# A change to a kernel

A Trainium2 kernel in raw Bass. Each change is traced through the code before it is run; then its result is given, and at the end why.

## The inputs

From the reference program:

~~~python
D_MODEL = 1024
BATCH = 1
SEQ = 256
DEPTH = 2
N_HEADS = 16
HEAD_DIM = D_MODEL // N_HEADS
N_KV_GROUPS = 4
HEADS_PER_GROUP = N_HEADS // N_KV_GROUPS
N_BRANCH = 3
CMP_LEN = 32
CMP_STRIDE = 16
CMP_HIDDEN = 4 * HEAD_DIM
SLC_LEN = 64
SLC_TOP_N = 16
WINDOW = 512
Q_BLOCK = 64
D_FF = 2816
CONV_WIDTH = 3
RMS_EPS = 1e-6
NEG_INF = -1e30
FORCE_SCORE = 1e30
GRID_W = 64
CTX_LEN = 256
N_MIXERS = 3
Q_BLOCK_2 = 128
ROPE_BASE = 10000.0
NORM_EPS = 1e-6
DIFF_DH = 64
DIFF_HEADS = D_MODEL // (2 * DIFF_DH)
GQA_DH = 128
GQA_HEADS = D_MODEL // GQA_DH
GQA_KV_HEADS = max(GQA_HEADS // 4, 1)
GQA_GROUP = GQA_HEADS // GQA_KV_HEADS
GLA_HEADS = 4
GLA_DK = D_MODEL // 2
GLA_DV = D_MODEL
GLA_DK_H = GLA_DK // GLA_HEADS
GLA_DV_H = GLA_DV // GLA_HEADS
GLA_GATE_RANK = 16
GLA_TAU = 16.0
GLA_CHUNK = 64
FFN_HIDDEN = ((8 * D_MODEL // 3 + 255) // 256) * 256
N_A = len(range(0, DEPTH, N_MIXERS))
N_B = len(range(1, DEPTH, N_MIXERS))
N_C = len(range(2, DEPTH, N_MIXERS))
def setup_inputs(seed=0):
    out = dict(first_inputs(seed))
    for name, value in second_inputs(seed + 1).items():
        if name != "x":
            out[name + "_2"] = value
    return out
def setup_inputs(seed=0):
    import zlib
    import numpy as np
    out = dict(_drawn_inputs(seed))
    spreads = {}
    factors = {'ada_b': 2.814,
     'kv_norm_g': 3.07,
     'kv_ada_b': 8.0,
     'cmp_pos': 3.199,
     'ada_b_2': 5.0,
     'norm1_g_2': 8.0,
     'norm2_g_2': 8.0,
     'diff_q_norm_2': 8.0,
     'diff_k_norm_2': 8.0,
     'diff_lambda_q1_2': 64.0,
     'diff_lambda_k1_2': 64.0,
     'diff_lambda_q2_2': 8.0,
     'diff_lambda_k2_2': 8.0,
     'diff_subln_2': 8.0,
     'gqa_q_norm_2': 8.0,
     'gqa_k_norm_2': 8.0}
    for name, (base, spread) in spreads.items():
        noise = np.random.default_rng([zlib.crc32(name.encode()), seed]).standard_normal(out[name].shape)
        drawn = base * np.exp(spread * noise) if base else spread * noise
        out[name] = jnp.asarray(drawn.astype(out[name].dtype))
    for name, factor in factors.items():
        out[name] = (out[name] * factor).astype(out[name].dtype)
    return out
~~~

## The kernel

This version passes the check below. Parts that the changes do not touch are left out, as marked.

~~~python
from contextlib import ExitStack, contextmanager
import concourse.bass as bass
import numpy as np
from concourse import mybir
F32 = mybir.dt.float32
F32R = mybir.dt.float32r
ALU = mybir.AluOpType
ACT = mybir.ActivationFunctionType
AX_X = mybir.AxisListType.X
P = 128
D = 1024
KC = D // P
# ... lines 13 to 24 left out
CMP_LEN, CMP_STRIDE = 32, 16
N_CMP = (SEQ - CMP_LEN) // CMP_STRIDE + 1
NB = GROUPS * N_CMP
MASKED = -1e30
GELU_SCALE = (2.0 / np.pi) ** 0.5
GRID_W = 64
LAMBDA_INIT = 0.2
# ... lines 32 to 38 stand in the diff
        self.marks = {}
        self.now = {}
    def done(self, ins, sem, label=None, by=1):
        ins.then_inc(sem, by)
# ... lines 43 to 48 left out
def trace(nc, t, io, out, stop):
    ctx = ExitStack()
    with ctx:
# ... lines 52 to 68 left out
        cols = sb("cols", [P, 512])
# ... lines 70 to 78 left out
        bank_all = ctx.enter_context(nc.psum_tensor("bank", [P, 8, 512], F32))
        bank = [bank_all[:, i, :] for i in range(8)]
# ... lines 81 to 85 left out
        lo_done = sem("lo_done")
# ... lines 87 to 89 left out
        ada_sum = sem("ada_sum")
        ada_col = sem("ada_col")
# ... lines 92 to 109 left out
        col_at = {}
# ... lines 111 to 131 left out
        def rv(v):
            return v if v < CMP_AT else v + 1
        def made_by_dve(m):
            return [v for s in subs if s["dv"] for v in range(s["v"], s["v"] + s["nvec"]) if rv(v) < m]
# ... lines 136 to 143 left out
        def acc_base(v):
            return 8 * len(made_by_dve(rv(v)))
        def mv(s, j):
            return VECS.index(s["v0"] + j)
        def bias_col(p):
            v = VECS[p]
            if v < 9:
                return col_at["ada_b"] + v * KC
            if v < 11:
                return col_at["kv_ada_b"] + (v - 9) * KC
            if v < 20:
                return col_at["ada_b"] + (v - 2) * KC
            return col_at["ada_b_2"] + (v - 20) * KC
        def ada_src(p):
            v = VECS[p]
            if v < 9:
                return io["ada_w"][0], v
            if v < 11:
                return io["kv_ada_w"], v - 9
            if v < 20:
                return io["ada_w"][1], v - 11
            return io["ada_w_2"][(v - 20) // 6], (v - 20) % 6
        def norm_col(layer, sub, which):
            return col_at["norm_g"] + ((layer * 3 + sub) * 2 + which) * KC
        plan = [("prologue",)]
        N = dict(unit=0, vec=2, chunk=0, bstep=0, silu=0, step=[0, 0, 0])
        def add(kind, w_in, w_out, T, nvec, v0, g_pre, g_post, weight, steps, parts, bsteps, Td=None):
            hb, slots = (2048, 0) if len(subs) in (4, 5, 6) else (0, 0 if (Td or T) == 512 else 2048)
            s = dict(n=len(subs), kind=kind, Td=Td or T, hb=hb, slots=slots, A=1 if len(subs) == 4 else 0, xb=0 if T == 256 and len(subs) not in (3, 4) else 4, cs=(1, 0) if kind == "diff" else (0, 1),
                     ks=[3, 4, 5, 6, 7, 0, 1, 2] if kind == "diff" else list(range(KC)), w_in=w_in, w_out=w_out, T=T, v=N["vec"], nvec=nvec, v0=v0, dv=len(subs) in (0, 2, 4, 6), u=N["unit"], c=N["chunk"],
                     b=N["bstep"], sc=N["silu"], sb=list(N["step"]), g_pre=g_pre, g_post=g_post, weight=weight,
                     post=g_post is not None, units=steps * parts, bsteps=bsteps)
            N["unit"] += steps * parts + bsteps
            N["vec"] += nvec
            N["chunk"] += 2 * steps if kind in ("ffn", "conv") else 0
            N["bstep"] += bsteps
            if kind == "ffn":
                N["silu"] += 2 * steps
            for q in range(parts if kind in ("ffn", "conv") else 0):
                N["step"][q] += steps
            subs.append(s)
        subs = []
        half, one = 0.5, 1.0
        add("ffn", io["ffn_w_in"][0, 0], io["ffn_w_out"][0, 0], 256, 5, 0, norm_col(0, 0, 0), norm_col(0, 0, 1), half, 11, 2, 11)
        add("conv", io["a_w_in"][0], io["a_w_out"][0], 256, 2, 3, norm_col(0, 1, 0), norm_col(0, 1, 1), one, 4, 3, 4)
# ... lines 189 to 198 stand in the diff
        def x_mark(si, tt):
            prev = si - 1
            while prev >= 0 and (not subs[prev]["bsteps"] or tt >= subs[prev]["Td"] // P):
                prev -= 1
            return None if prev < 0 else (f"s{prev}", "x", tt, 1)
        n_units = subs[-1]["u"] + subs[-1]["units"] + subs[-1]["bsteps"]
# ... lines 205 to 208 left out
        def for_b(eng, s, f):
            if s["bsteps"] == FC // 2 and not s["dv"]:
# ... lines 211 to 217 left out
            else:
                for j in range(s["bsteps"]):
                    f(j, None)
# ... lines 221 to 227 stand in the diff
        nsa_slots = []
        for J in range(len(nsa_jobs) + 7):
            if 0 <= J - 2 < len(nsa_jobs):
                nsa_slots += [("t", J - 2, kt) for kt in range((nsa_jobs[J - 2][3] + P - 1) // P)]
# ... lines 232 to 238 stand in the diff
            return 2.0 ** (-8.0 * (g * R + r + 1) / HEADS)
        flat_gate = gate_b[:, :, :].rearrange("p c d -> p (c d)")
        flat_diag = diag[:, :, :].rearrange("p h d -> p (h d)")
        flat_ada = ada[:, :, :].rearrange("p s n -> p (s n)")
        flat_astat = astat[:, :, :, :].rearrange("p b k r -> p (b k r)")
        class Wide:
            def __init__(w, s):
# ... lines 246 to 248 left out
                w.rope = io["rope64"] if w.diff else io["rope128"]
# ... lines 250 to 283 left out
        def gate_bank(s, h):
            return bank[h if s["kind"] in ("nsa", "gqa") else 4 + h if s["kind"] == "conv" else 6 + h]
# ... lines 286 to 317 left out
        def h_at(buf, s, k, tt, n=1):
# ... lines 319 to 363 left out
        def _(sp):
            def load_unit(u, src, k, i=None, per=0, n=None):
                s = u % RING
                if u >= RING or i is not None:
                    sp.wait_ge(lo_done, u - RING + 1 + (0 if i is None else i * per))
                dst = stage[:, s, 0:k * (n or UNIT // k)].rearrange("p (k n) -> p k n", k=k)
                sp.dma_start(dst, src).then_inc(w_landed[s], 16)
            def load_vec(v, src, j, half, i=None):
                for q in (2 * half, 2 * half + 1):
# ... lines 373 to 376 left out
                    if n >= ADA_RING or i is not None:
                        back = ring_free(n - ADA_RING + (0 if i is None else VEC_UNITS))
                        per = 8 if back[0] is acc_s else VEC_UNITS
                        sp.wait_ge(back[0], back[1] if i is None else back[1] - per + i * per)
                    c0 = j * D if i is None else i * D + j * D
                    a = src[q * 2 * P:(q + 1) * 2 * P, bass.ds(c0, D)].rearrange("(k p) n -> p k n", p=P)
                    sp.dma_start(ada[:, s, :].rearrange("p (k n) -> p k n", k=2), a).then_inc(ada_landed[s], 16)
            def col_unit(w, c0):
                return w[:, bass.ds(c0, WCOL)].rearrange("(k p) n -> p k n", p=P)
            def row_unit(w, r0):
                return w[bass.ds(r0, 2 * P), :].rearrange("(k p) n -> p k n", p=P)
# ... lines 388 to 398 left out
            sp.dma_start(xs[:, 0:2, :], io["x"][0].rearrange("(t p) d -> p t d", p=P)).then_inc(x_landed, 16)
            load_vec(0, *ada_src(0), 0)
            for k in range(RING):
                load_unit(k, subs[0]["w_in"][:, k % 2 * FF + k // 2 * WCOL:k % 2 * FF + (k // 2 + 1) * WCOL].rearrange("(k p) n -> p k n", p=P), KC)
            load_vec(0, *ada_src(0), 1)
            load_vec(1, *ada_src(1), 0)
            load_vec(1, *ada_src(1), 1)
            def load_cmp(kv):
                for q in range(2):
                    n = CMP_AT * VEC_UNITS + 2 * kv + q
                    sp.wait_ge(*ring_free(n - ADA_RING))
                    src = io["cmp_w1"][kv][q * D:(q + 1) * D, :].rearrange("(c p) h -> p c h", p=P)
                    sp.dma_start(ada[:, n % ADA_RING, :].rearrange("p (c h) -> p c h", c=KC), src).then_inc(ada_landed[n % ADA_RING], 16)
            cmp_late = []
            def load_tables(s):
                w = Wide(s)
                prev = subs[s["n"] - 1]
                sp.wait_ge(pe_s, t.at((f"s{prev['n']}", "gate", prev["Td"] // 256 - 1, 1)))
# ... lines 417 to 419 left out
                for k in range(2):
                    src = io[w.norms[k]][0].partition_broadcast(P).unsqueeze(1).broadcast_to([P, w.hh, w.dh])
                    sp.dma_start(flat_diag[:, 512 + k * 256:768 + k * 256].rearrange("p (h d) -> p h d", d=w.dh),
                                 src).then_inc(tables_landed, 16)
                if w.diff:
                    for k, name in enumerate(("q1", "k1", "q2", "k2")):
                        sp.dma_start(lam_in[:, k, :], io[f"diff_lambda_{name}_2"][0].partition_broadcast(P)).then_inc(lam_landed, 16)
            def b_units(s, u):
                def one_unit(j, i):
                    r0 = j * 2 * P if i is None else i * (RING * 2 * P) + j * 2 * P
                    load_unit(u + j, row_unit(s["w_out"], r0), 2, i, RING)
                    if s["dv"] and s["nvec"] == 5 and j == 1:
                        load_vec(s["v"] + 3, *ada_src(s["v"] + 3), 1)
                    if s["dv"] and s["nvec"] == 5 and j in (6, 10):
                        load_vec(s["v"] + 4, *ada_src(s["v"] + 4), j // 10)
                for_b(sp, s, one_unit)
# ... lines 436 to 442 stand in the diff
                            c1 = FF + k * WCOL if i is None else i * (3 * WCOL) + (FF + k * WCOL)
                            if i is not None or u + 2 * k >= RING:
                                load_unit(u + 2 * k, col_unit(s["w_in"], c0), KC, i, 6)
                            if i is not None or u + 2 * k + 1 >= RING:
                                load_unit(u + 2 * k + 1, col_unit(s["w_in"], c1), KC, i, 6)
# ... lines 448 to 453 stand in the diff
                        load_unit(u + 2 * k, col_unit(s["w_in"], k * WCOL), KC)
                        load_unit(u + 2 * k + 1, col_unit(s["w_in"], FF + k * WCOL), KC)
                        if s["nvec"] == 5 and k == 9:
                            load_vec(s["v"] + 3, *ada_src(s["v"] + 3), 0)
                    b_units(s, u + 22)
                elif s["kind"] == "conv":
                    sp.dma_start(w2[:, :, :], io["cmp_w2"].rearrange("k (h p) d -> p (k h) d", p=P)).then_inc(late_landed, 16)
                    sp.dma_start(xs[:, 2:4, :], io["ctx_2"][0].rearrange("(t p) d -> p t d", p=P)).then_inc(late_landed, 16)
                    halves = {2: (0, 0), 3: (0, 1), 6: (1, 0), 9: (1, 1)}
                    for n in range(12):
                        load_unit(u, col_unit(s["w_in"], (1, 2, 0)[n % 3] * D + n // 3 * WCOL), KC)
                        u += 1
                        if n in halves:
                            vi, half = halves[n]
                            load_vec(s["v"] + vi, *ada_src(s["v"] + vi), half)
                    b_units(s, u)
                elif s["kind"] in ("kv", "nsa", "diff", "gqa"):
                    if s["kind"] in ("diff", "gqa"):
                        load_tables(s)
                    for k in range(s["units"]):
                        if s["kind"] == "nsa" and k == 4:
# ... lines 475 to 482 left out
                    if s["kind"] == "nsa":
                        for k in range(s["nvec"]):
                            for half in range(2):
                                load_vec(s["v"] + k, *ada_src(s["v"] + k), half)
            for tt in range(2):
                sp.wait_ge(dve_s, t.at(x_mark(len(subs), tt)))
# ... lines 489 to 491 left out
        def _(pool):
# ... lines 493 to 537 left out
            def nsa_pool(tag):
                for i, (g_, tt, br, nk) in enumerate(nsa_jobs):
# ... lines 540 to 543 left out
                    if br == 0:
                        pool.wait_ge(pool_s, t.at((tag, "add", c - 1)))
                    t.done(g.tensor_tensor(o_sum[k % 2], o_sum[k % 2], o_add[c % 2], ALU.add), pool_s, (tag, "add", c))
# ... lines 547 to 558 left out
        def _(act):
            a = nc.scalar
            def split(n, i=None, per=0):
                if i is None and n >= n_units:
                    return
                s = n % RING
                k = 0 if i is None else i * per
                act.wait_ge(w_landed[s], 16 * (n // RING + 1) + (0 if i is None else i * (16 * per // RING)))
                if n >= RING or i is not None:
                    act.wait_ge(w_used, n - RING + 1 + k)
                a.copy(w_hi[:, s, :], stage[:, s, :]).then_inc(hi_done, 1)
            def mid_split(s, j, i=None, first=False):
                T = s["Td"]
# ... lines 572 to 590 left out
                a.copy(h_hi[:, o + slot * 2 * T:o + (slot + 1) * 2 * T], mid[:, bass.ds(c, 2 * T)]).then_inc(mhi_done, 1)
# ... lines 592 to 682 left out
            def gate(s, tag, c):
                for h in range(2):
                    act.wait_ge(pe_s, t.at((tag, "gate", c, h)))
                    t.done(a.copy(gate_b[:, c, h * 512:(h + 1) * 512], gate_bank(s, h)[:, :]), act_s, (tag, "gateb", c, h))
# ... lines 687 to 747 left out
            def wide_act(s, tag):
# ... lines 749 to 752 left out
                for n in range(s["units"] + 1):
# ... lines 754 to 778 left out
                    if 0 <= i < w.nk:
                        act.wait_ge(pe_s, t.at((tag, "ut", i)))
                        for c in range(2):
                            k = w.tiles(i) * P
                            if w.diff and i == 0 and c == 0:
                                act.wait_ge(*ring_free(rv(s["v"] - 1) * VEC_UNITS + 3))
# ... lines 785 to 847 left out
            act.wait_ge(dve_s, t.at("cols"))
# ... lines 849 to 853 left out
            for si, s in enumerate(subs):
# ... lines 855 to 860 left out
                T = s["T"]
                if s["kind"] == "ffn":
                    def step(j, i=None):
                        per = 6
# ... lines 865 to 897 left out
                def turn_over(j, i):
                    if i is not None or j + 1 < s["bsteps"]:
                        mid_split(s, j + 1, i)
                    if i is not None or j + AHEAD < s["bsteps"]:
                        split(s["u"] + s["units"] + j + AHEAD, i, RING)
                    if j == 0 and i is None and s["kind"] in ("nsa", "gqa"):
                        gate(s, tag, 0)
                    if j == 1 and i is None and early_half(nxt):
                        first_half(s, nxt)
                nxt = subs[si + 1] if si + 1 < len(subs) else None
                table(ACT.Sqrt)
                for_b(act, s, turn_over)
            boundary(subs[-1], None)
        @block.vector
        def _(dve):
            v = nc.vector
            def split(n, i=None, per=0):
                if i is None and n >= n_units:
                    return
                s = n % RING
                dve.wait_ge(hi_done, n + 1 + (0 if i is None else i * per))
                v.tensor_tensor(w_lo[:, s, :], stage[:, s, :], w_hi[:, s, :].bitcast(F32), ALU.subtract).then_inc(lo_done, 1)
            def mid_split(s, j, i=None):
                T = s["Td"]
# ... lines 922 to 926 left out
                v.tensor_tensor(h_lo[:, r], mid[:, bass.ds(c, 2 * T)], h_hi[:, r].bitcast(F32), ALU.subtract).then_inc(mlo_done, 1)
            def vec_row(vi, i=None, z=4):
                dve.wait_ge(ada_used, ring_free(rv(vi) * VEC_UNITS + 3)[1] + (0 if i is None else i * VEC_UNITS))
                v.tensor_copy(ada_row[:, :], bank[z][:, :]).then_inc(ada_rowed, 1)
            def vec_col(vi, i=None, z=5, o=0):
                dve.wait_ge(ada_sum, rv(vi) + 1 + (0 if i is None else i))
                src = bank[z][:, o:o + 16].rearrange("p (c s h) -> p s h c", c=4, s=2)
                for st in range(2):
                    if i is None:
                        dst, b = modv[:, vi, 8 * st:8 * st + 8], cols[:, bias_col(vi):bias_col(vi) + 8]
                    else:
                        flat = modv[:, :, :].rearrange("p v c -> p (v c)")
                        dst = flat[:, bass.ds(i * 16 + (vi * 16 + 8 * st), 8)]
                        b = cols[:, bass.ds(i * 8 + bias_col(vi), 8)]
                    ins = v.tensor_tensor(dst.rearrange("p (h c) -> p h c", h=2), src[:, st], b.rearrange("p (h c) -> p h c", h=2), ALU.add)
                ins.then_inc(ada_col, 1)
            def acc_ops(vi, ks, i=None):
                b = 0 if VECS[vi] < 20 else 1
                for kk in ks:
                    q, k = kk // 2, kk % 2
                    n = rv(vi) * VEC_UNITS + q
# ... lines 948 to 950 left out
                    if kk == 0:
                        dve.wait_ge(ada_sum, rv(vi) + (0 if i is None else i))
                        ins = v.tensor_scalar(acc, w, cond[:, b, kk, 0:1], None, ALU.mult)
                    else:
                        dve.wait_ge(acc_s, acc_base(vi) + kk + (0 if i is None else i * 8))
                        ins = v.scalar_tensor_tensor(out=acc, in0=w, scalar=cond[:, b, kk, 0:1], in1=acc, op0=ALU.mult, op1=ALU.add)
                    ins.then_inc(acc_s, 1)
            def acc_col(vi, z, i=None):
                dve.wait_ge(ada_sum, rv(vi) + (1 if i is None else i))
                src = bank[z][:, 0:32].rearrange("p (c j) -> p c j", j=4)[:, :, 0]
                if i is None:
# ... lines 962 to 968 stand in the diff
                for st in range(s["T"] // 256):
                    g = cols[:, s["g_pre"]:s["g_pre"] + 8]
                    t.done(v.scalar_tensor_tensor(out=modc[:, s["A"], 8 * st:8 * st + 8], in0=modv[:, mv(s, 1), 8 * st:8 * st + 8],
                                                  scalar=1.0, in1=g, op0=ALU.add, op1=ALU.mult), dve_s, (tag, "A", st))
            def mean(kind, tt, src, mark):
                dve.wait_ge(act_s, t.at(src))
                t.done(v.tensor_scalar(st(kind, tt, 2), st(kind, tt, 0), 1.0 / D, EPS, ALU.mult, ALU.add), dve_s, mark)
            def inverse(kind, tt, src, mark):
                dve.wait_ge(act_s, t.at(src))
                t.done(v.reciprocal(st(kind, tt, 4), st(kind, tt, 3)), dve_s, mark)
                dve.wait_ge(dve_s, t.at(mark))
            def y_update(s, tt):
# ... lines 981 to 995 left out
                for h in range(2):
                    x = xs[:, tt, h * 512:(h + 1) * 512]
                    dve.wait_ge(dve_s, t.at((tag, "upd", tt, h)))
                    if s["post"]:
                        t.done(v.scalar_tensor_tensor(out=x, in0=upd(h), scalar=st(0, tt, 4), in1=x, op0=ALU.mult, op1=ALU.add),
                               dve_s, (tag, "x", tt, h))
                    else:
                        t.done(v.tensor_tensor(x, upd(h), x, ALU.add), dve_s, (tag, "x", tt, h))
# ... lines 1004 to 1012 left out
            def affine(s, k, tt, src_tag):
                tag = f"s{s['n']}"
                dve.wait_ge(pe_s, t.at((src_tag, "tr", tt, k // 4)))
                if s["A"]:
                    if tt:
                        dve.wait_ge(pool_s, t.at((tag, "lo", group_of(s, k, 0), 0)))
                    else:
                        dve.wait_ge(pool_s, t.at((src_tag, "lo", group_of(subs[s["n"] - 1], k, 0), 0)))
                        dve.wait_ge(pool_s, t.at((src_tag, "lo", group_of(subs[s["n"] - 1], k, 1), 1)))
                t.done(v.tensor_scalar(h32(s, k, tt), xt(s, tt, k), modc[:, s["A"], k:k + 1], modv[:, mv(s, 0), k:k + 1], ALU.mult, ALU.add),
# ... lines 1023 to 1037 left out
            def boundary(prev, s):
# ... lines 1039 to 1045 left out
                one = [lambda k=k, tt=tt: affine(s, k, tt, tag) for tt in range(2) for k in range(KC)]
# ... lines 1047 to 1065 left out
            def gate(s, tag, st):
                if st == 0:
                    dve.wait_ge(ada_col, rv(mv(s, 2)) + 1)
                gv = modv[:, mv(s, 2), 8 * st:8 * st + 8]
                if s["post"]:
                    t.done(v.scalar_tensor_tensor(out=modc[:, 2, 8 * st:8 * st + 8], in0=gv, scalar=s["weight"],
                                                  in1=cols[:, s["g_post"]:s["g_post"] + 8], op0=ALU.mult, op1=ALU.mult), dve_s, (tag, "G", st))
                    gv = modc[:, 2, 8 * st:8 * st + 8]
                    dve.wait_ge(dve_s, t.at((tag, "G", st)))
                for h in range(2):
                    if st:
                        dve.wait_ge(pe_s, t.at((tag, "gate", st - 1, h)))
                    for k in range(4):
                        ins = v.tensor_scalar(diag[:, h, k * P:(k + 1) * P], ident[:, :], gv[:, 4 * h + k:4 * h + k + 1], None, ALU.mult)
                    t.done(ins, dve_s, (tag, "diag", st, h))
            def kv_dve(s, tag):
# ... lines 1082 to 1095 left out
                for kv in range(2):
                    for c in range(16):
                        dve.wait_ge(dve_s, t.at((tag, "ev", kv, 1)))
                        src = kc2[:, kv, :, 2 * c:2 * c + CMP_STRIDE * (N_CMP - 1) + 1:CMP_STRIDE]
# ... lines 1100 to 1113 left out
                v.scalar_tensor_tensor(out=gT, in0=hx2, scalar=1.0, in1=hx, op0=ALU.add, op1=ALU.mult).then_inc(ada_col, 1)
            def nsa_dve(s, tag):
# ... lines 1116 to 1128 left out
                for J in range(len(jobs) + 8):
                    if 0 <= J - 4 < len(jobs):
# ... lines 1131 to 1140 left out
                        else:
                            dst = o_add[c % 2]
                            if c >= 2:
                                dve.wait_ge(pool_s, t.at((tag, "add", c - 2)))
# ... lines 1145 to 1194 left out
            def wide_dve(s, tag):
# ... lines 1196 to 1198 left out
                dve.wait_ge(tables_landed, 64 if w.diff or subs[0]["kind"] == "gqa" else 128)
# ... lines 1200 to 1263 left out
            def diff_dve(s, tag, w):
# ... lines 1265 to 1268 left out
                for J in range(len(jobs) + 1):
# ... lines 1270 to 1278 left out
                    if 0 <= J - 1:
# ... lines 1280 to 1288 left out
                        t.done(v.scalar_tensor_tensor(out=p0, in0=p1, scalar=astat[:, b, 4, 0:1], in1=p0, op0=ALU.mult, op1=ALU.add), dve_s, (tag, "p", i))
                    if J >= 8 and J % 4 == 0:
                        osum((J - 8) // 4)
                gate(s, tag, 0)
                osum(7)
                dve.wait_ge(dve_s, t.at((tag, "osum", 7)))
                t.done(v.tensor_scalar(ada_row[:, 32:64], ada_row[:, 0:32], 1.0 / P, EPS, ALU.mult, ALU.add), dve_s, (tag, "omean"))
# ... lines 1296 to 1302 left out
                gate(s, tag, 1)
# ... lines 1304 to 1326 left out
            t.done(v.tensor_copy(cols[:, 0:ncol], bank[0][:, 0:ncol]), dve_s, "cols")
            for tt in range(2):
                x_norm(subs[0], tt)
            split(0)
            split(1)
            for vi in range(2):
                vec_row(vi)
                vec_col(vi)
            for si, s in enumerate(subs):
                tag = f"s{si}"
                if s["A"] == 0:
                    if not early_half(s):
                        mod_in(s, tag)
# ... lines 1340 to 1345 stand in the diff
                        split(u + 2 * j + 2, i, 6)
                        split(u + 2 * j + 3, i, 6)
                        if j == 10 and T == 512:
                            gate(s, tag, 1)
                        for q in range(2):
# ... lines 1351 to 1357 left out
                            v.tensor_tensor(mid[:, bass.ds(o, T)], silu_t[:, q, 0:T], bank[2 + q][:, 0:T], ALU.mult).then_inc(mid_done, 1)
                    def block3(j0, i):
                        for j in range(3):
                            step(j, i)
                            if s["dv"]:
                                if j == 0 and i is not None:
                                    acc_col(s["v"], 5, i)
# ... lines 1365 to 1368 left out
                        if has_vec(s, i) and not s["dv"]:
                            vec_col(s["v"], i)
                    for_steps(dve, s, block3)
                    for j in (9, 10):
                        if j == 10:
                            gate(s, tag, 0)
# ... lines 1375 to 1377 left out
                        if s["dv"] and j == 9:
                            acc_col(s["v"] + 2, 5)
                        if s["nvec"] == 5:
                            acc_ops(s["v"] + 3, range(0, 4) if j == 9 else range(4, 6))
                elif s["kind"] == "conv":
# ... lines 1383 to 1395 stand in the diff
                            k = 2 * j + q
                            cs, vp = silu_t[:, q, 0:256], conv_t[:, q, 0:258]
                            y1, y2 = silu_t[:, q, 256:512], silu_t[:, q, 0:256]
                            L = lambda x: (tag, x, k)
# ... lines 1400 to 1410 left out
                            w = lambda m: cols[:, w0 + m * KC + k:w0 + m * KC + k + 1]
                            t.done(v.tensor_scalar(y1, vp[:, 0:256], w(0), None, ALU.mult), dve_s, L("y0"))
                            dve.wait_ge(dve_s, t.at(L("y0")))
                            t.done(v.scalar_tensor_tensor(out=y2, in0=vp[:, 1:257], scalar=w(1), in1=y1, op0=ALU.mult, op1=ALU.add), dve_s, L("y1"))
                            dve.wait_ge(dve_s, t.at(L("y1")))
                            t.done(v.scalar_tensor_tensor(out=y1, in0=vp[:, 2:258], scalar=w(2), in1=y2, op0=ALU.mult, op1=ALU.add), dve_s, L("y2"))
                            dve.wait_ge(dve_s, t.at(L("y2")))
                            if q == 0:
                                dve.wait_ge(part_done[2], s["sb"][2] + j + 1)
                            else:
                                dve.wait_ge(w_used, u + 3 * j + 3)
# ... lines 1422 to 1427 stand in the diff
                elif s["kind"] == "nsa":
                    nsa_dve(s, tag)
                elif s["kind"] in ("diff", "gqa"):
                    wide_dve(s, tag)
                if s["kind"] not in ("ffn", "conv") or T == 512:
                    mid_split(s, 0)
                def turn_over(j, i):
                    if i is not None or j + 1 < s["bsteps"]:
                        mid_split(s, j + 1, i)
                    if i is not None or j + AHEAD < s["bsteps"]:
                        split(s["u"] + s["units"] + j + AHEAD, i, RING)
                    if j == 0 and i is None and s["kind"] in ("nsa", "gqa"):
                        gate(s, tag, 0)
                    if j == 1 and i is None and early_half(nxt):
                        first_half(nxt)
                    if s["nvec"] == 5:
                        if j < 2:
                            acc_ops(s["v"] + 3, (6 + j,))
                        if j == 3:
                            acc_col(s["v"] + 3, 2)
                        if j in last_acc:
                            acc_ops(s["v"] + 4, last_acc[j])
# ... lines 1450 to 1457 stand in the diff
            m = nc.tensor
            def vec_acc(vi, half, i=None, z0=4):
                b = 0 if VECS[vi] < 20 else 1
                for q in (2 * half, 2 * half + 1):
                    n = rv(vi) * VEC_UNITS + q
# ... lines 1463 to 1471 left out
            def vec_sum(vi, i=None, z=5, o=0):
                k = 0 if i is None else i
                if vi or i is not None:
                    pe.wait_ge(ada_col, rv(vi) + k)
                pe.wait_ge(ada_rowed, rowed(rv(vi)) + k)
                for c in range(4):
                    ins = m.matmul(bank[z][:, o + 4 * c:o + 4 * c + 4], ada_row[:, c * P:(c + 1) * P], sel[:, :], start=True, stop=True)
                ins.then_inc(ada_sum, 1)
            def acc_sum(vi, z, i=None):
                pe.wait_ge(acc_s, acc_base(vi) + (8 if i is None else i * 8))
                pe.wait_ge(ada_col, rv(vi) + (0 if i is None else i - 1))
                for c in range(KC):
                    ins = m.matmul(bank[z][:, 4 * c:4 * c + 4], acc[:, c * P:(c + 1) * P], ones[:, 0:4], start=True, stop=True)
                ins.then_inc(ada_sum, 1)
            def cols_product(s, dst, slot, q, first=False):
                T, ks = s["T"], s["ks"]
                if first and T == 512:
                    pe.wait_ge(dve_s, t.at((f"s{s['n']}", "h32", ks[3], s["cs"][1])))
                for k in ks:
                    if first:
# ... lines 1492 to 1506 left out
            def gate(s, tag, c):
                for h in range(2):
                    if c:
                        pe.wait_ge(act_s, t.at((tag, "gateb", c - 1, h)))
                    pe.wait_ge(dve_s, t.at((tag, "diag", c, h)))
                    t.done(m.matmul(gate_bank(s, h)[:, :], ones[:, :], diag[:, h, :], start=True, stop=True), pe_s, (tag, "gate", c, h))
            def down(s, tag, after, after_s):
                T = s["Td"]
                n_tiles = T // P
                nb = s["bsteps"]
                o = s["slots"]
                u = s["u"] + s["units"]
                pe.wait_ge(ada_col, rv(s["v"] + (2 if s["dv"] else s["nvec"] - 1)) + 1)
                if s["kind"] in ("ffn", "conv"):
                    pe.wait_ge(act_s, t.at((tag, "gateb", T // 256 - 1, 1)))
                if T == 512 and s["kind"] == "ffn":
# ... lines 1523 to 1527 left out
                def products(j, i, tt, kcs=(0, 1), halves=((0, 1),)):
                    slot, ms = (u + j) % RING, j % RING
                    for hs in halves:
                        for kc in kcs:
                            first = i is None and j == 0 and kc == 0
                            last = j == nb - 1 and kc == 1 and i is None
                            r = o + (2 * ms + kc) * T + tt * P
                            passes = ((h_hi, w_hi), (h_hi, w_lo), (h_lo, w_hi))
                            for n, (a_, w_) in enumerate(passes):
                                for h in hs:
                                    ins = m.matmul(y_bank(T, tt, h)[:, :], a_[:, r:r + P],
                                                   w_[:, slot, kc * D + h * 512:kc * D + (h + 1) * 512],
                                                   start=first and n == 0, stop=last and n == 2)
# ... lines 1541 to 1554 left out
                if s["kind"] in ("nsa", "gqa"):
                    gate(s, tag, 0)
# ... lines 1557 to 1559 left out
                if s["dv"]:
                    for j in range(2, nb - 2):
                        step(j, None)
                        if j == 2 and s["nvec"] == 5:
                            pe.wait_ge(mid_done, s["c"] + 2 * nb)
                            acc_sum(s["v"] + 3, 2)
                elif nb == FC // 2:
# ... lines 1567 to 1569 left out
                    step(nb - 3, None)
                for tt in range(n_tiles):
                    for j in range(nb - 2, nb):
                        if tt == 0:
                            ready(j)
# ... lines 1575 to 1582 stand in the diff
            def rows_product(s, tag, dst, slot, tt, width, first):
                T, ks = s["T"], s["ks"]
                if first and T == 512 and tt // 2 == s["cs"][0]:
                    pe.wait_ge(pool_s, t.at(lo_mark(s, ks[-1], tt // 2)))
                for k in ks:
                    if first:
# ... lines 1589 to 1592 left out
                    m.matmul(dst, h_hi[:, r], w_lo[:, slot, c], start=False, stop=False)
                    ins = m.matmul(dst, h_lo[:, r], w_hi[:, slot, c], start=False, stop=(k == ks[-1]))
                return ins
            def kv_pe(s, tag):
# ... lines 1597 to 1602 stand in the diff
                            if (n - 2) % 2 == 0 or n - 2 == 1 or q == 0:
                                pe.wait_ge(eng, t.at((tag, "ev", who, q)))
                        if n in (3, 5):
                            ins = rows_product(s, tag, bank[2 * (n % 2)][:, q * 256:(q + 1) * 256], (u + n) % RING, q, WCOL, False)
# ... lines 1607 to 1614 left out
                for q in range(VEC_UNITS):
# ... lines 1616 to 1619 left out
                    if q == 0 and s["n"] + 1 < len(subs):
                        pe.wait_ge(pool_s, t.at(lo_mark(subs[s["n"] + 1], KC - 1)))
# ... lines 1622 to 1628 left out
                pe.wait_ge(ada_col, CMP_AT + 1)
# ... lines 1630 to 1640 left out
            def nsa_pe(s, tag):
# ... lines 1642 to 1663 left out
                for J in range(len(jobs) + 7):
# ... lines 1665 to 1674 left out
                    if J in nsa_vec:
                        vi, half = s["v"] + nsa_vec[J][0], nsa_vec[J][1]
                        if not half and vi > s["v"]:
                            pe.wait_ge(ada_rowed, rowed(rv(vi - 1)))
# ... lines 1679 to 1708 left out
                    if J >= 6 and (J - 6) % 3 == 2:
                        k = (J - 6) // 3
                        n = nsa_slot["f", k, 0]
                        pe.wait_ge(pool_s, t.at((tag, "add", 2 * k + 1)))
# ... lines 1713 to 1717 left out
            def wide_pe(s, tag):
# ... lines 1719 to 1753 left out
                for J in range(len(jobs) + 3):
# ... lines 1755 to 1767 left out
                    if 0 <= J - 2 < len(jobs):
                        i = J - 2
                        h, tt, k0 = jobs[i]
                        src, dst = (probs_d[i % 2][0], bank[4 + i % 2]) if w.diff else (probs_g[i % 2], bank[2 + i % 2])
# ... lines 1772 to 1813 left out
            pe.wait_ge(dve_s, t.at("cols"))
            for tt in range(2):
                turn(subs[0], tt)
            for vi in range(2):
                vec_acc(vi, 0)
                vec_acc(vi, 1)
                vec_sum(vi)
            def fills(s):
                return s is not None and s["n"] > 0 and s["nvec"] > 0 and s["xb"] == 0 and s["kind"] != "nsa" and not s["dv"]
            for si, s in enumerate(subs):
                tag = f"s{si}"
                u, c, T = s["u"], s["c"], s["T"]
                def up_step(j, i, parts, banks, first, also=None):
                    k = 0 if i is None else i * 3
                    for part in range(parts):
                        n = u + parts * j + part
                        pe.wait_ge(lo_done, n + 1 + k * parts)
                        for q in range(2):
                            if s["kind"] == "ffn":
                                if part == 0 and (s["sc"] + 2 * j + q >= 2 or i is not None):
                                    pe.wait_ge(silu_done, s["sc"] + 2 * j + q - 1 + 2 * k)
                                if part == 1 and (c + 2 * j + q >= 2 or i is not None):
                                    pe.wait_ge(mid_done, c + 2 * j + q - 1 + 2 * k)
                            elif j:
                                if part < 2:
                                    pe.wait_ge(dve_s, t.at((tag, "v", 2 * (j - 1) + q)))
                                else:
                                    pe.wait_ge(mid_done, c + 2 * (j - 1) + q + 1)
                            ins = cols_product(s, bank[banks[part] + q], n % RING, q, first and part == 0 and q == 0)
                            ins.then_inc(w_used if q else part_done[part], 1)
                            if also:
                                for f in also.get((part, q), ()):
                                    f()
                if s["kind"] == "ffn":
                    def block3(j0, i):
                        for j in range(3):
                            first = i is None and j == 0
                            if j < 2 and has_vec(s, i) and not first and not s["dv"]:
                                vec_acc(s["v"], j, i)
                            also = None
                            if s["dv"] and j == 0 and i is not None:
                                also = {(0, 1): (lambda: acc_sum(s["v"], 5, i),)}
                            elif first and s["nvec"] and not fills(s) and not s["dv"]:
                                also = {(0, 0): (lambda: vec_acc(s["v"], 0),)}
                            up_step(j, i, 2, (0, 2), first, also)
                        if has_vec(s, i) and not s["dv"]:
                            vec_sum(s["v"], i)
                    for_steps(pe, s, block3)
                    also = {}
                    up_step(9, None, 2, (0, 2), False, {(0, 1): (lambda: acc_sum(s["v"] + 2, 5),)} if s["dv"] else None)
                    if T == 256:
                        also[1, 0] = (lambda: gate(s, tag, 0),)
                    else:
                        also[0, 1] = (lambda: gate(s, tag, 0),)
                        also[1, 0] = (lambda: gate(s, tag, 1),)
                    up_step(10, None, 2, (0, 2), False, also)
                elif s["kind"] == "conv":
                    v0, v1 = s["v"], s["v"] + 1
                    def early_gate():
                        pe.wait_ge(ada_col, rv(v1) + 1)
                        gate(s, tag, 0)
                    up_step(0, None, 3, (0, 2, 6), True)
                    vec_acc(v0, 1)
                    up_step(1, None, 3, (0, 2, 6), False, {(0, 1): (lambda: vec_sum(v0),)})
# ... lines 1878 to 1884 stand in the diff
                elif s["kind"] == "nsa":
                    nsa_pe(s, tag)
                elif s["kind"] in ("diff", "gqa"):
                    wide_pe(s, tag)
                nxt = subs[si + 1] if si + 1 < len(subs) else None
                n_tiles = s["Td"] // P
                def after(tt):
                    if nxt and n_tiles == 4 and tt >= 2:
                        turn(nxt, tt - 2)
# ... lines 1894 to 1899 stand in the diff
                        turn(nxt, n_tiles - 1)
    return t
NAMES = ["x", "c", "ada_w", "ada_b", "norm_g", "ffn_w_in", "ffn_w_out", "a_w_in", "a_conv", "a_w_out", "kv_norm_g",
         "kv_ada_w", "kv_ada_b", "kv_w", "cmp_pos", "cmp_w1", "cmp_w2", "b_w_in", "b_w_out", "c_2", "ctx_2", "c_ctx_2",
         "ada_w_2", "ada_b_2", "norm1_g_2", "norm2_g_2", "ffn_w_gu_2", "ffn_w_down_2", "diff_w_in_2", "diff_w_out_2",
# ... lines 1905 to 1914 left out
def program(nc, shapes, marks):
    io = {n: nc.dram_tensor(f"in_{n}", shapes[n], F32, kind="ExternalInput").ap() for n in NAMES + ["rope64", "rope128"]}
    out = nc.dram_tensor("out_0", (1, SEQ, D), F32, kind="ExternalOutput").ap()
    return trace(nc, Tally(marks), io, out, STOP).marks
# ... lines 1919 to 1930 left out
~~~

## The check

Each version is built for the chip and then run in the instruction-level simulator with its race detector on. The run must end, and the outputs must be finite and agree with the reference within bounds. A version can fail by a data race, a semaphore race, a deadlock, NaN or inf, wrong values, a read of memory that it has not written, or a refusal by the build. The simulator fills memory that was never written with NaN and refuses most reads of bytes that still belong to an earlier tile. The race detector takes semaphore waits and drains, with what follows from them, as order. Queue order serves between TensorE's matmuls and transposes, except in the row-tile case below; on another engine it does not order a compute instruction's write after an earlier compute instruction's read, whatever the distance. It also counts as data races, when nothing orders them, two engines on one PSUM bank and 32-partition quadrant, reads included; two matmuls from different row tiles of one tiling mode into one bank and quadrant; and two Pool instructions in which different Q7 cores both read or both write the same 16 partitions, the cores being counted from each operand's start partition. A wait on an engine's compute instruction covers its earlier compute instructions. Most reads of SBUF or PSUM bytes last written under another tensor's name are refused, padding included.

## Change 1, to the kernel above

~~~diff
--- before.py
+++ after.py
@@ -32,7 +32,7 @@
 AHEAD = 2
 VEC_UNITS = 4
 CMP_AT = 14
-VECS = [*range(9), 11, 12, 13, 9, 10, *range(14, 27), 28, 29, 30, 27, 31]
+VECS = [*range(9), 11, 9, 10, 12, 13, *range(14, 25), 28, 29, 30, 25, 26, 27, 31]
 class Tally:
     def __init__(self, marks=None):
         self.known = marks
@@ -189,10 +189,10 @@
         add("ffn", io["ffn_w_in"][0, 1], io["ffn_w_out"][0, 1], 256, 5, 6, norm_col(0, 2, 0), norm_col(0, 2, 1), half, 11, 2, 11)
         add("kv", io["kv_w"], None, 256, 0, 9, col_at["kv_norm_g"], None, one, 6, 1, 0)
         add("ffn", io["ffn_w_in"][1, 0], io["ffn_w_out"][1, 0], 256, 5, 11, norm_col(1, 0, 0), norm_col(1, 0, 1), half, 11, 2, 11)
-        add("nsa", io["b_w_in"][0], io["b_w_out"][0], 256, 8, 14, norm_col(1, 1, 0), norm_col(1, 1, 1), one, 5, 1, 4)
+        add("nsa", io["b_w_in"][0], io["b_w_out"][0], 256, 6, 14, norm_col(1, 1, 0), norm_col(1, 1, 1), one, 5, 1, 4)
         add("ffn", io["ffn_w_in"][1, 1], io["ffn_w_out"][1, 1], 256, 3, 17, norm_col(1, 2, 0), norm_col(1, 2, 1), half, 11, 2, 11)
         add("diff", io["diff_w_in_2"][0], io["diff_w_out_2"][0], 512, 0, 20, col_at["norm1_g_2"], None, one, 12, 1, 4)
-        add("ffn", io["ffn_w_gu_2"][0], io["ffn_w_down_2"][0], 512, 1, 23, col_at["norm2_g_2"], None, one, 11, 2, 11)
+        add("ffn", io["ffn_w_gu_2"][0], io["ffn_w_down_2"][0], 512, 3, 23, col_at["norm2_g_2"], None, one, 11, 2, 11)
         add("gqa", io["gqa_w_in_2"][0], io["gqa_w_out_2"][0], 512, 0, 26, col_at["norm1_g_2"] + KC, None, one, 6, 1, 4, Td=256)
         add("ffn", io["ffn_w_gu_2"][1], io["ffn_w_down_2"][1], 256, 1, 29, col_at["norm2_g_2"] + KC, None, one, 11, 2, 11)
         subs = subs[:stop]
@@ -221,7 +221,9 @@
         def y_bank(T, tt, h):
             return bank[(4 + 2 * tt + h) % 8]
         def has_vec(s, i):
-            return s["dv"] or s["nvec"] == 5 or s["nvec"] == 1 and i is None
+            return s["dv"] or s["nvec"] == 3 or s["nvec"] == 1 and i is None
+        def pause_bank(nxt):
+            return 5 if nxt["xb"] == 0 else 2
         def unit_part(s, tag, n, q):
             return (w_used, s["u"] + n + 1) if q else (pe_s, t.at((tag, "pu", n)))
         nsa_jobs = [(g, tt, br, N_CMP if br == 0 else (tt + 1) * P) for g in range(GROUPS) for tt in range(2) for br in (1, 2, 0)]
@@ -232,7 +234,7 @@
             if J >= 6 and (J - 6) % 3 == 2:
                 nsa_slots.append(("f", (J - 6) // 3, 0))
         nsa_slot = {x: n for n, x in enumerate(nsa_slots)}
-        nsa_vec = {1 + 4 * n // 3: (n // 2, n % 2) for n in range(16)}
+        nsa_vec = {2 + 2 * n: (n // 2, n % 2) for n in range(12)}
         def last_slot(i):
             return nsa_slot["t", i, (nsa_jobs[i][3] + P - 1) // P - 1]
         def slope(g, r):
@@ -436,7 +438,8 @@
             for s in subs:
                 u = s["u"]
                 if s["kind"] == "ffn":
-                    src, j0 = ada_src(s["v"]) if s["nvec"] else (None, 0)
+                    first = ada_src(s["v"])
+                    later = ada_src(s["v"] + 1) if s["nvec"] > 1 else (None, 0)
                     def block3(k0, i):
                         for k in range(3):
                             c0 = k * WCOL if i is None else i * (3 * WCOL) + k * WCOL
@@ -448,6 +451,7 @@
                             if i is None and cmp_late:
                                 load_cmp(cmp_late.pop())
                             if k != (1 if s["dv"] else 2) and has_vec(s, i):
+                                src, j0 = first if i is None else (later[0], later[1] - 1)
                                 load_vec(s["v"], src, j0, min(k, 1), i)
                     for_steps(sp, s, block3)
                     for k in (9, 10):
@@ -962,7 +966,8 @@
                     dst, b = modv[:, vi, 0:8], cols[:, bias_col(vi):bias_col(vi) + 8]
                 else:
                     dst = modv[:, :, :].rearrange("p v c -> p (v c)")[:, bass.ds(i * 16 + (vi - 1) * 16, 8)]
-                    b = cols[:, bass.ds(i * 8 + (bias_col(vi) - 8), 8)]
+                    per = bias_col(vi + 1) - bias_col(vi)
+                    b = cols[:, bass.ds(i * per + (bias_col(vi) - per), 8)]
                 v.tensor_tensor(dst, src, b, ALU.add).then_inc(ada_col, 1)
             def mod_in(s, tag):
                 dve.wait_ge(ada_col, max(rv(mv(s, 0)), rv(mv(s, 1))) + 1)
@@ -1340,6 +1345,8 @@
                     if s["kind"] == "kv" and si + 1 < len(subs):
                         mod_in(subs[si + 1], f"s{si + 1}")
                     boundary(subs[si - 1] if si else None, s)
+                    if si and subs[si - 1]["nvec"] == 5:
+                        acc_col(subs[si - 1]["v"] + 4, pause_bank(s))
                 u, c, T = s["u"], s["c"], s["T"]
                 if s["kind"] == "ffn":
                     def step(j, i=None):
@@ -1383,13 +1390,13 @@
                     w0 = col_at["a_conv"]
                     for j in range(4):
                         split(u + 3 * j + 2)
-                        split(u + 3 * j + 3)
-                        split(u + 3 * j + 4)
                         if j == 1:
                             vec_col(s["v"])
                         if j == 3:
                             vec_col(s["v"] + 1)
-                            gate(s, tag, 0)
+                        split(u + 3 * j + 3)
+                        split(u + 3 * j + 4)
+                        if j == 3:
                             mid_split(s, 0)
                         for q in range(2):
                             n = c + 2 * j + q
@@ -1422,6 +1429,8 @@
                             v.tensor_tensor(mid[:, k * T:(k + 1) * T], y1, bank[6 + q][:, 0:256], ALU.mult).then_inc(mid_done, 1)
                         if j in (0, 2):
                             vec_row(s["v"] + j // 2)
+                        if j == 2:
+                            gate(s, tag, 0)
                 elif s["kind"] == "kv":
                     kv_dve(s, tag)
                     continue
@@ -1450,8 +1459,6 @@
                 nxt = subs[si + 1] if si + 1 < len(subs) else None
                 last_acc = {4: (0, 1), 5: (2,), 6: (3,), 8: (4, 5), 9: (6, 7)}
                 for_b(dve, s, turn_over)
-                if s["dv"] and s["nvec"] == 5:
-                    acc_col(s["v"] + 4, 2)
             boundary(subs[-1], None)
         @block.tensor
         def _(pe):
@@ -1575,8 +1582,6 @@
                         if j == nb - 1:
                             after(tt)
                         last = tt == n_tiles - 1 and j == nb - 1
-                        if tt == 0 and j == nb - 1 and s["dv"] and s["nvec"] == 5:
-                            acc_sum(s["v"] + 4, 2)
                         ins = products(j, None, tt, (0, 1), ((0,), (1,)) if last else ((0, 1),))
                         if tt == n_tiles - 1:
                             ins.then_inc(w_used, 1)
@@ -1597,6 +1602,8 @@
                 u, T = s["u"], s["T"]
                 for n in range(6):
                     pe.wait_ge(lo_done, u + n + 1)
+                    if n == 1:
+                        pe.wait_ge(ada_col, rv(subs[s["n"] - 1]["v"] + 4) + 1)
                     for q in range(2):
                         if n >= 2 and not (n in (3, 5) and q):
                             eng, who = (dve_s, n - 2) if n < 4 else (act_s, n - 2)
@@ -1878,7 +1885,7 @@
                     vec_acc(v1, 0)
                     up_step(2, None, 3, (0, 2, 6), False)
                     vec_acc(v1, 1)
-                    up_step(3, None, 3, (0, 2, 6), False, {(0, 1): (lambda: vec_sum(v1),), (1, 1): (early_gate,)})
+                    up_step(3, None, 3, (0, 2, 6), False, {(0, 0): (lambda: vec_sum(v1),), (2, 0): (early_gate,)})
                 elif s["kind"] == "kv":
                     kv_pe(s, tag)
                     continue
@@ -1894,6 +1901,8 @@
                 down(s, tag, after, nxt)
                 if nxt:
                     turn(nxt, n_tiles - 2)
+                    if s["nvec"] == 5:
+                        acc_sum(s["v"] + 4, pause_bank(nxt))
                     if fills(nxt):
                         vec_acc(nxt["v"], 0)
                     if not early_half(nxt):
~~~

### Trace

1. The hunks in order.
 - VECS is reordered (positions to vector ids).
 - The nsa sub's nvec goes from 8 to 6, and the first 512-wide ffn's from 1 to 3.
 - `has_vec` now tests `nvec == 3`, and `pause_bank` is new (bank 5 or 2).
 - `nsa_vec` goes from 16 halves to 12.
 - sp `block3` takes `src, j0` from `first`, or from `later` shifted by one.
 - `acc_col` takes its bias stride `per` from `bias_col(vi + 1) - bias_col(vi)`.
 - The DVE `acc_col` of vector v+4 moves from after `for_b` to after the next boundary. PE `acc_sum` moves from inside `down` to after the turn.
 - The conv `vec_col`, `gate` and `vec_sum` move.
 - `kv_pe` gains a wait on `ada_col` at n == 1.

2. Vector numbering. N["vec"] starts at 2.
 - sub0 ffn has nvec 5: v=2..6. Conv has 2: v=7,8. sub2 ffn has 5: 9..13. kv has 0: v=14. sub4 ffn has 5: 14..18.
 - nsa has 6: 19..24. sub6 ffn has 3: 25..27. diff has 0: v=28. sub8 ffn has 3: 28..30. gqa has 0: 31. sub10 has 1: v=31.
 - The total is 32. Before, nsa had 19..26, sub6 27..29, sub8 30 and sub10 31, also 32.

3. VECS length. New: 0..8 (9 entries), 11, 9, 10, 12, 13 (positions 9..13), 14..24 (positions 14..24), 28, 29, 30 (25..27), 25, 26, 27 (28..30), 31 (31). That is 32 entries and each id 0..31 appears once.

4. Are vectors made before use?
 - kv (v0=9) needs ids 9 and 10, at positions 10 and 11, made during sub2.
 - sub4 (v0=11) needs 11, 12, 13 at positions 9, 12, 13. Position 13 is sub2's fifth vector, finished by the moved `acc_col`.
 - nsa needs 14..16 at positions 14..16. sub6 needs 17..19 at 17..19; position 19 is made by nsa.
 - diff needs 20..22 at positions 20..22, made in nsa.
 - sub8 needs 23..25 at 23, 24 and 28. Position 28 is sub8's own first vector, and it is the gate (j=2).
 - gqa needs 26..28 at 29, 30 and 25: all made by sub8 or sub6. sub10 needs 29..31 at 26, 27 and 31, the last its own.
 - Conv needs 3, 4, 5 and sub2 needs 6, 7, 8; sub0 makes 2..6 and conv 7, 8. Id 8 at position 8 is sub2's gate. No vector is used before its maker.

5. Dynamic loop over vectors, i = 0..2 with the first trip peeled or not. `acc_col(vi, 5, i)` writes `modv` row i + vi − 1 with bias `i*per + bias_col(vi) - per`, so i=1 gives bias_col(vi).
 - For sub0, v=2: ids 2, 3, 4 have stride 8.
 - For sub2, v=9: ids 11, 9, 10. `bias_col(9)` for id 11 is ada_b + 9*KC; `bias_col(10)` for id 9 is kv_ada_b + 0. So per = kv_ada_b − ada_b − 72. With i=2 the address is bias_col(10), which is right. The third, position 11 (id 10), is taken by the static `acc_col(s["v"] + 2, 5)` at j=9. So in the loop only i=1 and i=2 run `acc_col`, which two points define exactly.
 - sub4, v=14: ids 14, 15, stride 8. sub6, v=25: ids 28, 29, stride 8.

6. The loads for the same loop. Is the source right? The static trip uses `first` (id 11: ada_w[1], column 0 after v−11=0). Dynamic trips use `later` with j0−1: for v=9, `ada_src(10)` is (kv_ada_w, 0), so j0 = −1 and `c0 = i*D + j*D` = 0 at i=1 and D at i=2. These are kv columns 0 and 1, ids 9 and 10.
 - For sub0: ids 2 and 3, j0 = 3−1 = 2, so i=1 gives 3 and i=2 gives 4.
 - sub6: ids 28, 29, 30: `(28-20)//6` = 1 and remainder 2; 29 gives (1,3), j0=2; i=1 gives 3, i=2 gives 4. Same tensor.
 - sub8: position 28, id 25 gives (0,5); position 29, id 26 gives (1,0), j0=−1; i=1 gives column 0, i=2 column 1. This closes for sp.
 - `bass.ds(c0, D)` with c0 = i*D − D is 0 at the smallest i, so no address is negative.

7. Non-dv subs in the loop. sub8 has n=8, and dv is n in (0, 2, 4, 6), so it is not dv and uses `vec_acc`, `vec_row`, `vec_col(s["v"], i)`. Its bias is `cols[:, bass.ds(i * 8 + bias_col(vi), 8)]` and its row is `i * 16 + vi * 16`. For ids 25, 26, 27 bias_col is ada_b_2 + 5*8, +6*8, +7*8: stride 8, consistent. `cond[:, b, ...]` uses b=1 for all ids ≥ 20.
 - For sub6, ids 28, 29, 30 all have b=1. For sub2, ids 11, 9, 10 all have b=0.

8. `has_vec` was true for nvec 5 and is now true for nvec 3. The nvec 5 subs are all dv, hence covered by `s["dv"]`; sub6 is dv too. sub8 enters through nvec 3, for every trip. sub10, with nvec 1, enters on i None only. The count is 3 for sub8, matching N["vec"]. `down` waits `s["v"] + nvec - 1` = 30 for sub8, which is made by trip 2.
 - Does sub8's gate come later? `gate` runs at j == 10, after the loop; `mv(s, 2)` is 28.

9. nsa: `{2 + 2 * n: (n // 2, n % 2) for n in range(12)}` gives J = 2..24. Jobs: GROUPS × 2 × 3; N_KV_GROUPS is 4, so 24 jobs and PE J runs to 30. All 12 halves are issued, vectors 19..24. sp loads `range(s["nvec"])` = 6, two halves each. `vec_sum` and the DVE row placement hinge on unprinted lines, which read `nsa_vec`, so no fault can be asserted there.

10. Moved `acc_sum(v+4)`. PE issues it after `down` and `turn(nxt, n_tiles-2)`, into `pause_bank(nxt)`. nvec 5 subs are 0, 2, 4; their next are conv (T=256, n=1, xb=4), kv (n=3, xb=0) and nsa (n=5).
 - `xb=0 if T == 256 and len(subs) not in (3, 4) else 4`: conv n=1 gives 0, kv n=3 gives 4, nsa n=5 gives 0.
 - So the pause bank is 5 for conv and nsa and 2 for kv.
 - With xb=0 the transposes presumably use banks 0..3. `y_bank(256, tt, h)` is banks 4..7; bank 5 is tt=0, h=1.
 - Could `acc_sum` overwrite y in bank 5 before DVE reads it? `turn(nxt, 0)` precedes it and transposes the x of tt=0, which depends on the update of tt=0 having read banks 4 and 5. Turn's wait is in left-out lines, but it must follow x's update or normalisation, which follows the bank read.
 - For kv, xb=4: transposes take banks 4..7 and bank 2 is not y's.

11. Order against later readers. `acc_col` on DVE comes after `boundary`, which runs the affines of both tiles; those wait on PE `tr` for tt=1, issued after `acc_sum` by PE, or in `turn(nxt, n_tiles - 1)` after it. `acc_sum` waits on `acc_s` 8 from `acc_ops(v+4)` with ks up to `last_acc[9]`, all inside `for_b`, before the boundary. Its second wait, `ada_col >= rv(vi)`, is met by `acc_col(v+3, 2)` at j=3. No cycle.
 - Is `mod_in(kv)` placed before `acc_col(13)`? kv needs positions 10 and 11: done.
 - `mod_in(subs[4])` waits `max(rv(mv(s,0)), rv(mv(s,1)))`, ids 11 and 12 at positions 9 and 12, both earlier than 13.

12. Is conv's modulation satisfied? sub0 v=2, v+4=6, id 6; conv uses 3, 4. nsa uses positions 14, 15; v+4=18 is later. `early_half` may route `mod_in`, but the ids are still earlier.

13. Bank reuse after `acc_sum`. In conv, `banks (0, 2, 6)`; bank 5 is next written by `vec_sum(v0)`, whose `pe.wait_ge(ada_col, rv(vi) + k)` with vi=7 requires `acc_col(6)` done. `vec_acc` uses bank 4.
 - In kv, bank 2 is `bank[2 * (n % 2)]` at n=1, and the new `pe.wait_ge(ada_col, rv(13) + 1)` = 14 covers it. DVE reaches `acc_col(13)` before `kv_dve`, and the n=0 product does not need kv_dve.
 - CMP_AT = 14, so rv(13)=13 and the compression uses 14: consistent.
 - In nsa, bank 5's use by attention is in left-out lines. rv(18) = 19, and nsa's own vec sums wait `ada_col` ≥ 20.

14. The conv reorder. `vec_sum(v1)` at (0, 0) of step 3 waits `ada_rowed`, supplied by `vec_row(s["v"] + 1)` at the end of DVE j=2. But DVE j=2 now ends with `gate(s, tag, 0)`, which waits `ada_col >= rv(mv(s, 2)) + 1`. Is that met? mv for id 5 is position 5: rv+1 = 6, earlier. So `gate` does not need v1.
 - `vec_row` precedes `gate` in j=2, so v1 goes on.
 - At j=3 DVE runs split(u+11), then `vec_col(8)`, then the splits of u+12 and u+13. PE step 3 part 0 needs lo of unit u+9, from j=2's `split(u + 3*2 + 3)`: met. part 1 needs u+10, from j=2: met. part 2 needs u+11, issued before `vec_col`.
 - `early_gate` at (2, 0) waits `ada_col >= rv(8) + 1` = 9, supplied by `vec_col(8)`, which needs `vec_sum(8)` at (0,0): earlier on PE.
 - split(u+11)'s `hi_done` comes from ACT, whose wait on `w_used` concerns ring slots of earlier units.

15. The gate's banks in conv are `bank[4 + h]`: 4 and 5. Bank 5 holds `vec_sum(v1)` until `vec_col(8)`, covered by the 9 above; bank 4 holds `vec_acc(v1)`, read by `vec_row` before `vec_sum`. `diag` is written at j=2 with no pending earlier gate reader: sub0's gate matmul was followed by its copies and by `down`.

16. Weighing. Ids, biases, loads and semaphore counts resolve. The riskiest new access is the pause `acc_sum` into bank 5 or 2, closed by the `ada_col` waits in conv and kv; nsa's use of bank 5 and the turn's waits lie in left-out lines. The forecast is that the version ends with agreeing outputs.

Verdict before the run: it passes the check (chance of passing: 70 in 100).

### Result

The version passed the check. It also gave the right result on a Trainium2 chip.

## Why change 1 passed

A near version failed with a data race:

~~~text
PsumBankConflict: PSUM bank conflict (core 0): PE WRITE(bank) and the earlier DVE READ(bank) both use PSUM bank 2, partitions 0-31, and nothing orders them: the earlier instruction is DVE instruction #485 and engine PE is only synchronized with DVE instructions through #484.
Prior Instruction I-5562 : DVE TensorTensor wait:S[ada_sum]>=14 out=[dt.float32@modv_set+208:[[512, 128], [1, 8]]] in=[dt.float32@bank_set+1024:[[4096, 128], [4, 8]], dt.float32@cols_set+88:[[512, 128], [1, 8]]] op=AluOpType.add  update:S[ada_col]++1
[cut]
~~~

From that version to this one:

~~~diff
--- before.py
+++ after.py
@@ -1603,4 +1603,6 @@
                 for n in range(6):
                     pe.wait_ge(lo_done, u + n + 1)
+                    if n == 1:
+                        pe.wait_ge(ada_col, rv(subs[s["n"] - 1]["v"] + 4) + 1)
                     for q in range(2):
                         if n >= 2 and not (n in (3, 5) and q):
~~~

The most fragile place is the pause between sub2 and kv. PE now issues `acc_sum(s["v"] + 4, pause_bank(nxt))` after `down` and the first turn. DVE reads the result with `acc_col(subs[si - 1]["v"] + 4, pause_bank(s))` only after `boundary`. For kv `xb` is 4, so the bank is 2, and the product of n == 1 in `kv_pe` writes bank 2 too. Its line is left out: the printed `rows_product` call on `bank[2 * (n % 2)]` runs only for n 3 and 5.

The near version's message pins the reader. `modv_set+208` is row 13 (13 × 16), `bank_set+1024` is bank 2 (2 × 512), and `ada_sum>=14` is `rv(13) + 1`. That is `acc_col(13)`, DVE #485. PE was synchronized only through #484, so `pe.wait_ge(lo_done, u + n + 1)` did not reach the read. The cut message does not print the PE instruction, but the repair places it at n == 1: a wait there comes too late for an earlier write, and from n == 2 on PE already waits for `ev` marks of `kv_dve`, which DVE reaches after `acc_col(13)`.

The added `pe.wait_ge(ada_col, rv(subs[s["n"] - 1]["v"] + 4) + 1)` waits for 14, which `acc_col(13)` itself supplies by `then_inc(ada_col, 1)`. DVE reaches it before `kv_dve`, so no cycle forms.

The rule is in the message: two engines on one bank and quadrant need an order. The Trainium skill's PSUM page says the chip does not arbitrate such overlaps and raises `PSUM_COLLISION`; the near version on a chip is not run.

The trace in hindsight. The forecast was right. Step 13 decided it: bank 2 at n == 1, `rv(13) + 1` = 14, and DVE reaching `acc_col(13)` before `kv_dve`. The near run and its repair confirm that exact pair. Step 11 closed the matching deadlock, since `mod_in(subs[4])` needs positions 9 and 12 only.

Step 10 has a false statement: its first paragraph gives conv `xb=4` and kv `xb=0`. The code gives conv 0 and kv 4, as the step's own next line says, and the pause banks that it derives (5 for conv and nsa, 2 for kv) are right.

Step 10 rested on a guess ("presumably use banks 0..3") and on the left-out waits of `turn`; step 11 on the left-out body of `boundary`; steps 9 and 13 on left-out nsa lines. Step 13 also took the bank of n == 1 from a line that is printed only for n 3 and 5. The passing run shows no conflict there in the simulator, and the chip gave the right result.

To carry over. When a PSUM result is moved to a later point and its reader on another engine moves too, find the next write to that bank and check that a wait before it covers the moved read (by its own increment or a later compute instruction's), not merely an earlier instruction of the reading engine.
